# Reordering the layer-0 front jobs: bias-row work moved behind the x transposes and the first query projections

A Trainium2 kernel in raw Bass, reviewed for correctness before it was run.

## The reference

~~~python
import math
import jax, jax.numpy as jnp
from jax import lax
import numpy as np
D_MODEL = 1024
BATCH = 1
SEQ = 256
DEPTH = 2
HEAD_DIM = 64
NUM_BUCKETS = 32
MAX_DISTANCE = 128
N_BIAS_HEADS = 16
A_HEADS = 8
A_KV = 2
A_WINDOW = 128
B_HEADS = 8
B_KV = 2
CMP_BLOCK = 32
CMP_STRIDE = 16
CMP_HIDDEN = 256
SLC_BLOCK = 64
SLC_TOPN = 16
B_WINDOW = 512
C_HEADS = 16
IDX_HEADS = 8
IDX_DIM = 32
C_TOPK_MAX = 256
D_FF = 2816
N_EXPERTS = 8
TOP_K = 2
Q_BLOCK = 128
SLC_Q_CHUNK = 64
ALPHA = (2.0 * DEPTH) ** 0.25
BETA = (8.0 * DEPTH) ** -0.25
LN_EPS = 1e-5
NEG = -1e30
POS_BIG = 1e30
A_Q = A_HEADS * HEAD_DIM
A_KVW = A_KV * HEAD_DIM
B_Q = B_HEADS * HEAD_DIM
B_KVW = B_KV * HEAD_DIM
W_IN0_SIZES = [A_Q, A_KVW, A_KVW, B_Q, 6 * B_KVW, 3 * B_HEADS]
W_IN0_COLS = sum(W_IN0_SIZES)
W_IN1_SIZES = [C_HEADS * HEAD_DIM, HEAD_DIM, HEAD_DIM, IDX_HEADS * IDX_DIM, IDX_DIM, IDX_HEADS]
W_IN1_COLS = sum(W_IN1_SIZES)
CMP_IN = CMP_BLOCK * HEAD_DIM
kernel_name = 'hybrid_swa_nsa_dsa_deepnorm'
f32 = jnp.float32
def _split_cols(x, sizes):
    return jnp.split(x, np.cumsum(sizes)[:-1].tolist(), axis=-1)
def layer_norm(x, g, b):
    xf = x.astype(f32)
    mu = xf.mean(-1, keepdims=True)
    var = jnp.square(xf - mu).mean(-1, keepdims=True)
    return ((xf - mu) * lax.rsqrt(var + LN_EPS) * g + b).astype(x.dtype)
def t5_bucket(dist):
    n = jnp.maximum(dist, 0)
    max_exact = NUM_BUCKETS // 2
    nf = jnp.maximum(n, 1).astype(f32)
    large = max_exact + (jnp.log(nf / max_exact) / math.log(MAX_DISTANCE / max_exact)
                         * (NUM_BUCKETS - max_exact)).astype(jnp.int32)
    large = jnp.minimum(large, NUM_BUCKETS - 1)
    return jnp.where(n < max_exact, n, large)
def swiglu(x, w_gate, w_up, w_down):
    return (jax.nn.silu(x @ w_gate) * (x @ w_up)) @ w_down
def banded_gqa(q, k, v, table, window, sinks):
    Bn, S, G, R, dh = q.shape
    pad = -(-(window - 1) // Q_BLOCK) * Q_BLOCK
    kw = pad + Q_BLOCK
    kp = jnp.pad(k, ((0, 0), (pad, 0), (0, 0), (0, 0)))
    vp = jnp.pad(v, ((0, 0), (pad, 0), (0, 0), (0, 0)))
    ki = jnp.arange(kw)[None, :]
    dist = jnp.arange(Q_BLOCK)[:, None] + pad - ki
    band = (dist >= 0) & (dist < window)
    bias = jnp.transpose(table[t5_bucket(dist)], (2, 3, 0, 1))
    scale = dh ** -0.5
    def one_block(i):
        start = i * Q_BLOCK
        qb = lax.dynamic_slice_in_dim(q, start, Q_BLOCK, axis=1)
        kb = lax.dynamic_slice_in_dim(kp, start, kw, axis=1)
        vb = lax.dynamic_slice_in_dim(vp, start, kw, axis=1)
        s = jnp.einsum('bqgrd,bkgd->bgrqk', qb, kb).astype(f32) * scale + bias
        valid = band & (start - pad + ki >= 0)
        s = jnp.where(valid, s, NEG)
        if sinks is None:
            p = jax.nn.softmax(s, axis=-1)
        else:
            sk = sinks.astype(f32)[None, :, :, None, None]
            m = jnp.maximum(s.max(-1, keepdims=True), sk)
            e = jnp.exp(s - m)
            p = e / (e.sum(-1, keepdims=True) + jnp.exp(sk - m))
        return jnp.einsum('bgrqk,bkgd->bqgrd', p.astype(vb.dtype), vb)
    out = lax.map(one_block, jnp.arange(S // Q_BLOCK))
    return jnp.moveaxis(out, 0, 1).reshape(Bn, S, G, R, dh)
def nsa_compress(kv, pos, w1, w2):
    Bn, S, G, dh = kv.shape
    n_cmp = (S - CMP_BLOCK) // CMP_STRIDE + 1
    idx = jnp.arange(n_cmp)[:, None] * CMP_STRIDE + jnp.arange(CMP_BLOCK)[None, :]
    blocks = kv[:, idx] + pos[:, None, :]
    blocks = jnp.moveaxis(blocks, 3, 2).reshape(Bn, n_cmp, G, CMP_BLOCK * dh)
    return jax.nn.gelu(blocks @ w1) @ w2
def nsa_selected(q, k, v, sel, table):
    Bn, S, G, R, dh = q.shape
    n_keys = sel.shape[-1] * SLC_BLOCK
    kb = k.reshape(Bn, S // SLC_BLOCK, SLC_BLOCK, G, dh).transpose(0, 3, 1, 2, 4)
    vb = v.reshape(Bn, S // SLC_BLOCK, SLC_BLOCK, G, dh).transpose(0, 3, 1, 2, 4)
    tbg = table.transpose(1, 0, 2)
    bi = jnp.arange(Bn)[:, None, None, None]
    gi = jnp.arange(G)[None, :, None, None]
    offs = jnp.arange(SLC_BLOCK)
    scale = dh ** -0.5
    def one_chunk(i):
        start = i * SLC_Q_CHUNK
        qc = lax.dynamic_slice_in_dim(q, start, SLC_Q_CHUNK, axis=1)
        sc = lax.dynamic_slice_in_dim(sel, start, SLC_Q_CHUNK, axis=2)
        kg = kb[bi, gi, sc].reshape(Bn, G, SLC_Q_CHUNK, n_keys, dh)
        vg = vb[bi, gi, sc].reshape(Bn, G, SLC_Q_CHUNK, n_keys, dh)
        kpos = (sc[..., None] * SLC_BLOCK + offs).reshape(Bn, G, SLC_Q_CHUNK, n_keys)
        dist = (start + jnp.arange(SLC_Q_CHUNK))[:, None] - kpos
        valid = (dist >= 0)[:, :, :, None, :]
        bias = jnp.moveaxis(tbg[gi, t5_bucket(dist)], 4, 3)
        s = jnp.einsum('bqgrd,bgqkd->bgqrk', qc, kg).astype(f32) * scale + bias
        p = jax.nn.softmax(jnp.where(valid, s, NEG), axis=-1)
        return jnp.einsum('bgqrk,bgqkd->bqgrd', p.astype(vg.dtype), vg)
    out = lax.map(one_chunk, jnp.arange(S // SLC_Q_CHUNK))
    return jnp.moveaxis(out, 0, 1).reshape(Bn, S, G, R, dh)
def nsa_attention(q, k_cmp, v_cmp, k_slc, v_slc, k_win, v_win, gates, table,
                  cmpk_pos, cmpk_w1, cmpk_w2, cmpv_pos, cmpv_w1, cmpv_w2):
    Bn, S, G, R, dh = q.shape
    scale = dh ** -0.5
    tpos = jnp.arange(S)
    kc = nsa_compress(k_cmp, cmpk_pos, cmpk_w1, cmpk_w2)
    vc = nsa_compress(v_cmp, cmpv_pos, cmpv_w1, cmpv_w2)
    n_cmp = kc.shape[1]
    cmp_end = jnp.arange(n_cmp) * CMP_STRIDE + (CMP_BLOCK - 1)
    dist_c = tpos[:, None] - cmp_end[None, :]
    valid_c = dist_c >= 0
    bias_c = jnp.transpose(table[t5_bucket(dist_c)], (2, 3, 0, 1))
    s_c = jnp.einsum('bsgrd,bngd->bgrsn', q, kc).astype(f32) * scale + bias_c
    p_c = jax.nn.softmax(jnp.where(valid_c, s_c, NEG), axis=-1) * valid_c
    o_cmp = jnp.einsum('bgrsn,bngd->bsgrd', p_c.astype(vc.dtype), vc)
    n_slc = S // SLC_BLOCK
    n_sel = min(SLC_TOPN, n_slc)
    ci = np.arange(n_cmp)[:, None] * CMP_STRIDE
    sj = np.arange(n_slc)[None, :] * SLC_BLOCK
    overlap = np.clip(np.minimum(ci + CMP_BLOCK, sj + SLC_BLOCK) - np.maximum(ci, sj), 0, None) / CMP_BLOCK
    imp = jnp.einsum('bgrsn,nj->bgsj', p_c, jnp.asarray(overlap, dtype=f32))
    blk = jnp.arange(n_slc)
    cur = (tpos // SLC_BLOCK)[:, None]
    forced = (blk == 0) | (blk == cur) | (blk == cur - 1)
    adm = blk * SLC_BLOCK <= tpos[:, None]
    score = jnp.where(forced, POS_BIG, jnp.where(adm, imp, NEG))
    _, sel = lax.top_k(score, n_sel)
    o_slc = nsa_selected(q, k_slc, v_slc, sel, table)
    o_win = banded_gqa(q, k_win, v_win, table, B_WINDOW, None)
    g = jax.nn.sigmoid(gates.astype(f32))[..., None].astype(q.dtype)
    return g[:, :, 0] * o_cmp + g[:, :, 1] * o_slc + g[:, :, 2] * o_win
def dsa_attention(q, k, v, q_idx, k_idx, w_idx, table):
    Bn, S, H, dh = q.shape
    topk = min(C_TOPK_MAX, S // 4)
    scale = dh ** -0.5
    kpos = jnp.arange(S)
    bi = jnp.arange(Bn)[:, None, None]
    w_idx = w_idx.astype(f32)
    def one_block(i):
        start = i * Q_BLOCK
        qb = lax.dynamic_slice_in_dim(q, start, Q_BLOCK, axis=1)
        qib = lax.dynamic_slice_in_dim(q_idx, start, Q_BLOCK, axis=1)
        wib = lax.dynamic_slice_in_dim(w_idx, start, Q_BLOCK, axis=1)
        qpos = start + jnp.arange(Q_BLOCK)
        rel = jax.nn.relu(jnp.einsum('bqhd,bsd->bqhs', qib, k_idx).astype(f32))
        index_score = jnp.einsum('bqh,bqhs->bqs', wib, rel)
        index_score = jnp.where(kpos[None, :] <= qpos[:, None], index_score, NEG)
        _, sel = lax.top_k(index_score, topk)
        kg = k[bi, sel]
        vg = v[bi, sel]
        dist = qpos[:, None] - sel
        valid = (dist >= 0)[:, :, None, :]
        bias = jnp.moveaxis(table[t5_bucket(dist)], 3, 2)
        s = jnp.einsum('bqhd,bqkd->bqhk', qb, kg).astype(f32) * scale + bias
        p = jax.nn.softmax(jnp.where(valid, s, NEG), axis=-1)
        return jnp.einsum('bqhk,bqkd->bqhd', p.astype(vg.dtype), vg)
    out = lax.map(one_block, jnp.arange(S // Q_BLOCK))
    return jnp.moveaxis(out, 0, 1).reshape(Bn, S, H * dh)
def moe_swiglu(x, router, w_gate, w_up, w_down):
    xt = x.reshape(-1, x.shape[-1])
    logits = (xt @ router).astype(f32)
    top_v, top_i = lax.top_k(logits, TOP_K)
    gates = jax.nn.softmax(top_v, axis=-1)
    combine = jnp.sum(jax.nn.one_hot(top_i, N_EXPERTS, dtype=f32) * gates[..., None], axis=1)
    y = jnp.zeros_like(xt)
    for e in range(N_EXPERTS):
        y = y + combine[:, e:e + 1].astype(xt.dtype) * swiglu(xt, w_gate[e], w_up[e], w_down[e])
    return y.reshape(x.shape)
def even_layer(x, rel_bias, w_in, sinks, cmpk_pos, cmpk_w1, cmpk_w2, cmpv_pos, cmpv_w1, cmpv_w2,
               w_out, ln1_g, ln1_b, ffn_gate, ffn_up, ffn_down, ln2_g, ln2_b):
    Bn, S, _ = x.shape
    ra, rb = A_HEADS // A_KV, B_HEADS // B_KV
    qa, ka, va, qb, kvb, gb = _split_cols(x @ w_in, W_IN0_SIZES)
    table_a = rel_bias[:, :A_HEADS].reshape(NUM_BUCKETS, A_KV, ra)
    out_a = banded_gqa(qa.reshape(Bn, S, A_KV, ra, HEAD_DIM), ka.reshape(Bn, S, A_KV, HEAD_DIM),
                       va.reshape(Bn, S, A_KV, HEAD_DIM), table_a, A_WINDOW, sinks.reshape(A_KV, ra))
    kvb = kvb.reshape(Bn, S, 6, B_KV, HEAD_DIM)
    table_b = rel_bias[:, A_HEADS:A_HEADS + B_HEADS].reshape(NUM_BUCKETS, B_KV, rb)
    out_b = nsa_attention(qb.reshape(Bn, S, B_KV, rb, HEAD_DIM),
                          kvb[:, :, 0], kvb[:, :, 1], kvb[:, :, 2], kvb[:, :, 3], kvb[:, :, 4], kvb[:, :, 5],
                          gb.reshape(Bn, S, 3, B_KV, rb), table_b,
                          cmpk_pos, cmpk_w1, cmpk_w2, cmpv_pos, cmpv_w1, cmpv_w2)
    mix = jnp.concatenate([out_a.reshape(Bn, S, A_Q), out_b.reshape(Bn, S, B_Q)], axis=-1)
    x = layer_norm(ALPHA * x + mix @ w_out, ln1_g, ln1_b)
    return layer_norm(ALPHA * x + swiglu(x, ffn_gate, ffn_up, ffn_down), ln2_g, ln2_b)
def odd_layer(x, rel_bias, w_in, w_out, ln1_g, ln1_b, router, exp_gate, exp_up, exp_down, ln2_g, ln2_b):
    Bn, S, _ = x.shape
    q, k, v, qi, ki, wi = _split_cols(x @ w_in, W_IN1_SIZES)
    mix = dsa_attention(q.reshape(Bn, S, C_HEADS, HEAD_DIM), k, v,
                        qi.reshape(Bn, S, IDX_HEADS, IDX_DIM), ki, wi, rel_bias[:, :C_HEADS])
    x = layer_norm(ALPHA * x + mix @ w_out, ln1_g, ln1_b)
    return layer_norm(ALPHA * x + moe_swiglu(x, router, exp_gate, exp_up, exp_down), ln2_g, ln2_b)
def setup_inputs(seed: int = 0) -> dict:
    key = jax.random.key(seed)
    ks = jax.random.split(key, 28)
    def nrm(i, shape, scale):
        return jax.random.normal(ks[i], shape, dtype=jnp.float32) * scale
    d = D_MODEL
    return {
        'x': nrm(0, (BATCH, SEQ, d), 1.0),
        'rel_bias': nrm(1, (NUM_BUCKETS, N_BIAS_HEADS), 0.3),
        'l0_w_in': nrm(2, (d, W_IN0_COLS), d ** -0.5),
        'l0_sinks': nrm(3, (A_HEADS,), 0.5),
        'l0_cmpk_pos': nrm(4, (CMP_BLOCK, HEAD_DIM), 0.1),
        'l0_cmpk_w1': nrm(5, (CMP_IN, CMP_HIDDEN), CMP_IN ** -0.5),
        'l0_cmpk_w2': nrm(6, (CMP_HIDDEN, HEAD_DIM), CMP_HIDDEN ** -0.5),
        'l0_cmpv_pos': nrm(7, (CMP_BLOCK, HEAD_DIM), 0.1),
        'l0_cmpv_w1': nrm(8, (CMP_IN, CMP_HIDDEN), CMP_IN ** -0.5),
        'l0_cmpv_w2': nrm(9, (CMP_HIDDEN, HEAD_DIM), CMP_HIDDEN ** -0.5),
        'l0_w_out': nrm(10, (A_Q + B_Q, d), BETA * (A_Q + B_Q) ** -0.5),
        'l0_ln1_g': 1.0 + nrm(11, (d,), 0.01),
        'l0_ln1_b': nrm(12, (d,), 0.01),
        'l0_ffn_gate': nrm(13, (d, D_FF), d ** -0.5),
        'l0_ffn_up': nrm(14, (d, D_FF), d ** -0.5),
        'l0_ffn_down': nrm(15, (D_FF, d), BETA * D_FF ** -0.5),
        'l0_ln2_g': 1.0 + nrm(16, (d,), 0.01),
        'l0_ln2_b': nrm(17, (d,), 0.01),
        'l1_w_in': nrm(18, (d, W_IN1_COLS), d ** -0.5),
        'l1_w_out': nrm(19, (C_HEADS * HEAD_DIM, d), BETA * (C_HEADS * HEAD_DIM) ** -0.5),
        'l1_ln1_g': 1.0 + nrm(20, (d,), 0.01),
        'l1_ln1_b': nrm(21, (d,), 0.01),
        'l1_router': nrm(22, (d, N_EXPERTS), d ** -0.5),
        'l1_exp_gate': nrm(23, (N_EXPERTS, d, D_FF), d ** -0.5),
        'l1_exp_up': nrm(24, (N_EXPERTS, d, D_FF), d ** -0.5),
        'l1_exp_down': nrm(25, (N_EXPERTS, D_FF, d), BETA * D_FF ** -0.5),
        'l1_ln2_g': 1.0 + nrm(26, (d,), 0.01),
        'l1_ln2_b': nrm(27, (d,), 0.01),
    }
def reference(x, rel_bias, l0_w_in, l0_sinks, l0_cmpk_pos, l0_cmpk_w1, l0_cmpk_w2, l0_cmpv_pos,
              l0_cmpv_w1, l0_cmpv_w2, l0_w_out, l0_ln1_g, l0_ln1_b, l0_ffn_gate, l0_ffn_up, l0_ffn_down,
              l0_ln2_g, l0_ln2_b, l1_w_in, l1_w_out, l1_ln1_g, l1_ln1_b, l1_router, l1_exp_gate,
              l1_exp_up, l1_exp_down, l1_ln2_g, l1_ln2_b):
    layer_params = (
        (l0_w_in, l0_sinks, l0_cmpk_pos, l0_cmpk_w1, l0_cmpk_w2, l0_cmpv_pos, l0_cmpv_w1, l0_cmpv_w2,
         l0_w_out, l0_ln1_g, l0_ln1_b, l0_ffn_gate, l0_ffn_up, l0_ffn_down, l0_ln2_g, l0_ln2_b),
        (l1_w_in, l1_w_out, l1_ln1_g, l1_ln1_b, l1_router, l1_exp_gate, l1_exp_up, l1_exp_down,
         l1_ln2_g, l1_ln2_b),
    )
    for i in range(DEPTH):
        if i % 2 == 0:
            x = even_layer(x, rel_bias, *layer_params[i])
        else:
            x = odd_layer(x, rel_bias, *layer_params[i])
    return x
_drawn_inputs = setup_inputs
def setup_inputs(seed=0):
    import zlib
    import numpy as np
    out = dict(_drawn_inputs(seed))
    spreads = {}
    factors = {'l0_sinks': 8.0,
     'l0_cmpk_pos': 8.0,
     'l0_cmpv_pos': 4.576,
     'l0_ln1_g': 3.309,
     'l0_ln1_b': 3.2,
     'l0_ln2_g': 3.213,
     'l0_ln2_b': 3.327,
     'l1_ln1_g': 3.657,
     'l1_ln1_b': 4.549,
     'l1_ln2_g': 5.595,
     'l1_ln2_b': 6.234}
    for name, (base, spread) in spreads.items():
        noise = np.random.default_rng([zlib.crc32(name.encode()), seed]).standard_normal(out[name].shape)
        drawn = base * np.exp(spread * noise) if base else spread * noise
        out[name] = __import__('jax').numpy.asarray(drawn.astype(out[name].dtype))
    for name, factor in factors.items():
        out[name] = (out[name] * factor).astype(out[name].dtype)
    return out
~~~

## The kernel before

This version passed the check below.

Parts that the change does not touch are left out, as marked.

~~~python
import math
from contextlib import ExitStack
import numpy as np
import concourse.bass as bass
from concourse import mybir
F32 = mybir.dt.float32
F32R = mybir.dt.float32r
I32 = mybir.dt.int32
ALU = mybir.AluOpType
ACT = mybir.ActivationFunctionType
AX = mybir.AxisListType
P = 128
S = 256
TT = S // P
D = 1024
KD = D // P
DH = 64
F = 2816
FC = 256
NC = F // FC
NE = 8
CAP = P
HALF = 512
NB = 32
N_CMP = 15
CMP_HID = 256
CMP_PAIRS = 16
TOPK = S // 4
ALPHA = (2.0 * 2) ** 0.25
EPS = 1e-5
SCALE = DH ** -0.5
INV_SCALE = 8.0
NEG = -1e30
TAKEN = -3e38
MAXDIST = 128
# ... lines 36 to 39 left out
W_FLOATS = 16576
RING = 4
UP_SLOT = (0, 1, 2, 3, 0, 1, 2, 0, 3, 1, 2)
HI_BUF = (0, 1, 2, 3) * 4 + (0, 1, 2) * 2
DN_SLOT = tuple(q % RING for q in range(NC))
GU = KD * 2 * FC
DN = (FC // P) * D
C_ID, C_FLIP, C_UP, C_IOTA, C_TRI, C_ROW, C_BD = 0, 128, 256, 384, 640, 704, 705
C_COLS = 713
VEC = 384
# ... lines 50 to 61 left out
def build(nc, t, out, scratch):
    with ExitStack() as ctx:
        def sb(name, shape, dt=F32):
            return ctx.enter_context(nc.sbuf_tensor(name, shape, dt))
# ... lines 66 to 72 left out
        def sem(name):
            return ctx.enter_context(nc.semaphore(name))
        W = area("W", [P, W_FLOATS])
# ... lines 76 to 111 left out
        ps = [ctx.enter_context(nc.psum_tensor(f"ps{i}", [P, HALF], F32)) for i in range(8)]
# ... lines 113 to 121 left out
        g1 = gu[1]
        onehot = g1[0:NB, 0:VEC]
        negvec = g1[0:16, VEC:2 * VEC]
        rvec = g1[0:16, 2 * VEC:3 * VEC]
        posrow = g1[0:16, 1152:1408]
        vcbd = g1[0:120, 0:512]
# ... lines 128 to 145 left out
        blk = dn[3][:, 1024:1984].rearrange("p (v i n) -> p v i n", v=2, i=CMP_PAIRS)
        qaT, qbT = qbuf[:, 0:4, :], qbuf[:, 4:8, :]
        kaT, ksT, kwT = kvbuf[:, 0, :], kvbuf[:, 1, :], kvbuf[:, 2, :]
        lnp = qbuf[:, :, :].rearrange("p (a h) s -> p a (h s)", a=2)
        sg = kvbuf[:, 0:2, :]
# ... lines 151 to 155 left out
        moe_up_hi = [part(f"moe_up_hi{i}", over, first, DN)
                     for i, (over, first) in enumerate((("W", 0), ("W", DN), ("x", 0), ("xT", 0)))]
        dn_hi = [part("ffn_dn_hi", "gu3", 0, 2 * DN), part("moe_dn_hi", "W", GU, 2 * DN)]
        xTh = part("xT_hi", "xT", 0, KD * S)[:, :].rearrange("p (k s) -> p k s", k=KD)
        xTl = part("xT_lo", "W", KD * W1_COLS, KD * S)[:, :].rearrange("p (k s) -> p k s", k=KD)
        hTh = part("hT_hi", "W", 15424, 512)[:, :].rearrange("p (b s q) -> p b s q", b=2, s=2)
# ... lines 162 to 182 left out
        wr = W[:, 12288:12352].rearrange("p (k e) -> p k e", e=8)
        ones = W[:, 12352:12480]
        ld_x, ld_cst, ld_vec, ld_pos, ld_w2, ld_w1, ld_flat = [sem(n) for n in (
            "ld_x", "ld_cst", "ld_vec", "ld_pos", "ld_w2", "ld_w1", "ld_flat")]
        ld_win = [sem(f"ld_win_part{i}") for i in range(4)]
        ld_wout, ld_win1, ld_lnp, ld_wr, rvec_stored = [sem(n) for n in (
            "ld_wout", "ld_win1", "ld_lnp", "ld_wr", "rvec_stored")]
        gu_loaded = [sem(f"gu_loaded{i}") for i in range(RING)]
        dn_loaded = [sem(f"dn_loaded{i}") for i in range(RING)]
        gu_used, dn_used = sem("gu_used"), sem("dn_used")
        front_pe, front_v, front_a = sem("front_pe"), sem("front_v"), sem("front_a")
        t8a_made, vec_step = sem("t8a_made"), sem("vec_step")
        blk_made, cmp_pe, cmp_v, cmp_a = sem("blk_made"), sem("cmp_pe"), sem("cmp_v"), sem("cmp_a")
        w_added = sem("w_added")
        gates_exp, gates_made = sem("gates_exp"), sem("gates_made")
        at = [{n: sem(f"at{layer}_{n}") for n in (
            "scores", "biased", "negmax", "sink_arg", "exp", "sink_exp", "pt", "pt_v", "pt_a", "o", "o_out")} for layer in range(2)]
        lnx = [{n: sem(f"ln{i}_{n}") for n in ("var", "sd", "x")} for i in range(4)]
        tr = [{n: sem(f"tr{i}_{n}") for n in ("pe", "v", "a")} for i in range(5)]
        outp = [sem("outp0"), sem("outp1")]
        ffn_g0, ffn_silu, ffn_h, ffn_t, ffn_hTh, ffn_hTl = [sem(n) for n in (
            "ffn_g0", "ffn_silu", "ffn_h", "ffn_t", "ffn_hTh", "ffn_hTl")]
        hi_made, lo_made, gu_first_used = sem("hi_made"), sem("lo_made"), sem("gu_first_used")
        ffn_out0 = sem("ffn_out0")
        xT_hi, xT_lo, x_hi, x_lo = sem("xT_hi"), sem("xT_lo"), sem("x_hi"), sem("x_lo")
        pr_pe, pr_v, pr_a = sem("pr_pe"), sem("pr_v"), sem("pr_a")
        idx_pe, idx_relu, idx_acc, idx_causal, idx_sel, ts_made = [sem(n) for n in (
            "idx_pe", "idx_relu", "idx_acc", "idx_causal", "idx_sel", "ts_made")]
        logits_pe, logits_v, route_exp, mask_made, rank_pe, route_done, moe_ones = [sem(n) for n in (
            "logits_pe", "logits_v", "route_exp", "mask_made", "rank_pe", "route_done", "moe_ones")]
        moe_silu, moe_h, moe_t, moe_hTh, moe_hTl = [sem(n) for n in (
            "moe_silu", "moe_h", "moe_t", "moe_hTh", "moe_hTl")]
        pick_made, gathered, xg_a, xg_v = [sem(n) for n in ("pick_made", "gathered", "xg_a", "xg_v")]
        pickT_pe, pickT_a, ye_a, ye_v, scattered, y_added = [sem(n) for n in (
            "pickT_pe", "pickT_a", "ye_a", "ye_v", "scattered", "y_added")]
        stored = sem("stored")
        front = [("rvec",), ("pos",)] + [("xT", j) for j in range(4)]
        front += [("colsA", qaT, j, QA0 + P * j, 0) for j in range(4)] + [("cols", kaT, KA0, 0)]
        front += [("colsA", qbT, j, QB0 + P * j, 1) for j in range(4)]
        front += [("cmp", kv, P * kv, 2) for kv in range(2)]
        front += [("cols", ksT, KS0, 3), ("cols", kwT, KW0, 3)]
        front += [("v", tt) for tt in range(TT)] + [("flip", j) for j in range(8)]
        NF = len(front)
        def v_jobs(n):
            return (n + 1) // 2
        def a_jobs(n):
            return n // 2
        units0 = [(kind, qt, g) for kind in "ASW" for qt in range(2) for g in range(2)]
        units1 = [("C", qt, c) for qt in range(2) for c in range(4)]
        def heads_of(u):
            kind, qt, g = u
            return [4 * g, 4 * g + 2, 4 * g + 1, 4 * g + 3] if kind == "C" else list(range(4 * g, 4 * g + 4))
        proj1 = [("qi", 0), ("qi", 1), ("ki",), ("v", 0), ("v", 1), ("k",)] + [("q", m) for m in range(8)]
        NP1, N_FIRST = len(proj1), 6
        CMP_DONE = {"hidden": 1, "z": 5, "gelu": 10, "kv": 13, "centred": 17, "coef": 21, "turned": 22,
                    "taken0": 23, "mixed0": 24, "mixed1": 26}
        FFN_PARTS = 3 * NC
        def ffn_up_part(c, h):
            return 3 * c + h + 1 if c else h + 1
        def ffn_dn_part(c):
            return 3 * c + 3
        def moe_parts(e):
            return FFN_PARTS + 7 + 3 * NC * e
        def moe_up_part(e, q, h):
            return moe_parts(e) + 3 * (q - 3) + h + 2
        def moe_dn_part(e, q, last):
            return moe_parts(e) + (3 * (NC - 3) + q - (NC - 3) if last and q >= NC - 2 else 3 * q - 2)
        def moe_buffer_chunks(e, q):
            if q < 2:
                e, q = e - 1, q + NC
            n = NC * e + (q - 1 if q < NC else 2 * NC - q)
            return max(n, 0) if isinstance(n, int) else n
        def wait_for_chunks(eng, sem, n):
            if not isinstance(n, int) or n > 0:
                eng.wait_ge(sem, n)
        block = ctx.enter_context(nc.Block())
        @block.sync
        def _(sp):
            w = t["l0_w_in"].rearrange("(k p) c -> p k c", p=P)
            sp.dma_start(cst[:, :], t["consts"]).then_inc(ld_cst, 16)
            sp.dma_start(x[:, :, :], t["x"][0].rearrange("(a p) d -> p a d", p=P)).then_inc(ld_x, 16)
            for i in range(4):
                if i == 2:
                    sp.dma_start(w_cmp, t["l0_w_cmp"].rearrange("(k p) c -> p k c", p=P)).then_inc(ld_win[2], 16)
                    continue
                a, b = (0, QB0, 0, KS0)[i], (QB0, KS0, 0, W0_COLS)[i]
                sp.dma_start(w_in0[:, :, a:b], w[:, :, a:b]).then_inc(ld_win[i], 16)
                if i == 1:
                    sp.wait_ge(front_v, 1)
                    sp.dma_start(scratch, rvec).then_inc(rvec_stored, 16)
                    sp.wait_ge(rvec_stored, 16)
                    src = bass.AP(scratch.tensor, scratch.offset, [[1, P], [VEC, 16], [1, S]])
                    sp.dma_start(flat_T, src).then_inc(ld_flat, 16)
            sp.dma_start(w1k, t["l0_cmpk_w1"].rearrange("(i p) n -> p i n", p=P)).then_inc(ld_w1, 16)
            sp.dma_start(w1v, t["l0_cmpv_w1"].rearrange("(i p) n -> p i n", p=P)).then_inc(ld_w1, 16)
            sp.wait_ge(front_pe, NF)
            for q in range(NC):
                if q == 1:
                    sp.wait_ge(tr[1]["pe"], 4)
                if q >= 2:
                    sp.wait_ge(gu_used, q - 1)
                sp.dma_start(gu[q % 2][:, :], t["l0_ffn_gate_up"][q]).then_inc(gu_loaded[q % 2], 16)
                if q in (3, 5, 7, 9):
                    sp.wait_ge(outp[0], 4)
                    k = slice(q - 3, q - 1)
                    w = t["l1_w_in"].rearrange("(k p) c -> p k c", p=P)
                    sp.dma_start(w_in1[:, k, :], w[:, k, :]).then_inc(ld_win1, 16)
                if q >= 2:
                    sp.wait_ge(dn_used, q - 1)
                sp.dma_start(dn[q % 2][:, :], t["l0_ffn_down"][q]).then_inc(dn_loaded[q % 2], 16)
            def weights(name, e, q):
                w = t[name][bass.ds(e, 1)] if not isinstance(e, int) else t[name][e:e + 1]
                return w.rearrange("o c p n -> (o c) p n")[q]
            def load_up(e, count, q):
                s = UP_SLOT[q]
                if isinstance(count, int) and count == 0 and q < RING:
                    if s < 2:
                        sp.wait_ge(gu_used, NC if (NC - 1) % 2 == s else NC - 1)
                    else:
                        sp.wait_ge(dn_used, NC)
                else:
                    sp.wait_ge(gu_used, chunks_before(UP_SLOT, count + 1, q))
                sp.dma_start(gu[s][:, :], weights("l1_exp_gate_up", e, q)).then_inc(gu_loaded[s], 16)
            def load_down(e, count, q):
                s = DN_SLOT[q]
# ... lines 308 to 347 left out
        def _(pool):
            pool.wait_ge(front_v, v_jobs(NF))
            pool.wait_ge(front_a, a_jobs(NF))
            nc.gpsimd.affine_select(out=T8a[:, :, 0:P], in_=T8[:, 0:8, 0:P], pattern=[[0, 8], [1, P]],
                                    compare_op=ALU.is_gt, fill=INV_SCALE * NEG, base=0,
                                    channel_multiplier=-1).then_inc(t8a_made, 1)
            nc.gpsimd.tensor_copy(T8a[:, :, P:S], T8[:, 0:8, P:S]).then_inc(t8a_made, 1)
# ... lines 355 to 360 left out
            for i, (_, qt, c) in enumerate(units1):
# ... lines 362 to 366 left out
                nc.gpsimd.tensor_tensor(dst, T8[:, 4 * c:4 * c + 4, S - wk:S], rep(sel[:, qt, 0:wk], 4),
                                        ALU.add).then_inc(ts_made, 1)
        def copy_front(eng, copy, j, ready):
            bank, job = ps[j % 8], front[j]
            eng.wait_ge(front_pe, j + 1)
            kind = job[0]
            if kind == "pos":
                copy(pos2, bank[:, 0:32].rearrange("p (v i) -> p v i", v=2)).then_inc(ready, 1)
            elif kind == "xT":
                copy(xT[:, 2 * job[1]:2 * job[1] + 2, :], bank[:, :].rearrange("p (k s) -> p k s", k=2))\
                    .then_inc(ready, 1)
            elif kind == "colsA":
                copy(job[1][:, job[2], :], bank[:, 0:S]).then_inc(ready, 1)
            elif kind == "cols":
                copy(job[1], bank[:, 0:S]).then_inc(ready, 1)
            elif kind == "cmp":
# ... lines 383 to 412 left out
        def copy_tr(eng, copy, i, j, ready):
            eng.wait_ge(tr[i]["pe"], j + 1)
            copy(of_bank(xT, j), ps[j][:, :].rearrange("p (k s) -> p k s", k=4)).then_inc(ready, 1)
        @block.scalar
        def _(act):
            def copy(dst, src):
                return nc.scalar.copy(dst, src)
            act.dma_start(relb, t["rel_bias"]).then_inc(ld_vec, 16)
            act.dma_start(onehot, t["vecs"][:, 0:VEC]).then_inc(ld_vec, 16)
            act.dma_start(negvec, t["vecs"][0:16, VEC:2 * VEC]).then_inc(ld_vec, 16)
            act.dma_start(posrow[:, 0:P], t["l0_cmpk_pos"].rearrange("(i j) d -> i (j d)", j=2)).then_inc(ld_pos, 16)
            act.dma_start(posrow[:, P:2 * P], t["l0_cmpv_pos"].rearrange("(i j) d -> i (j d)", j=2))\
# ... lines 425 to 428 left out
            for j in range(1, NF, 2):
                copy_front(act, copy, j, front_a)
            act.wait_ge(front_pe, NF)
            act.dma_start(w_out, t["l0_w_out"].rearrange("(k p) c -> p k c", p=P)).then_inc(ld_wout, 16)
            act.wait_ge(front_v, v_jobs(NF))
            act.wait_ge(front_a, a_jobs(NF))
            nc.scalar.activation(gates, gates, ACT.Exp, scale=-1.0).then_inc(gates_exp, 1)
            def exps(a, units, i):
# ... lines 437 to 628 left out
                moe_hi_up(first, 2, 0)
                moe_hT_step(first, 0)
                moe_hi_up(first, 2, 1)
                moe_silu_step(first, 1)
                with act.Fori(first, first + NE - 1) as e:
                    expert(e, False)
                expert(first + NE - 1, True)
            act.wait_ge(lnx[2]["x"], TT)
            for tt in range(TT):
                copy(xh[:, tt, :], x[:, tt, :]).then_inc(x_hi, 1)
            moe_hi_up(0, 0, 0)
            moe_hi_up(0, 0, 1)
            act.wait_ge(logits_v, 1)
            nc.scalar.activation(comb, comb, ACT.Exp).then_inc(route_exp, 1)
            moe_pass(0)
            act.wait_ge(route_done, 1)
            over = act.value_load(overflow[0:1, 0:1], min_val=0, max_val=S)
            with act.If(over > CAP):
                moe_pass(1)
            for tt in range(TT):
                layer_norm_sd(3, tt)
        @block.vector
        def _(dve):
            steps = [0]
            def link(ins):
                steps[0] += 1
                ins.then_inc(vec_step, 1)
                dve.wait_ge(vec_step, steps[0])
            def note(ins):
                steps[0] += 1
                ins.then_inc(vec_step, 1)
            def copy(dst, src):
                return nc.vector.tensor_copy(dst, src)
            v = nc.vector
            link(v.memset(kcbd, 0.0))
            link(v.memset(csc, INV_SCALE * NEG))
            dve.wait_ge(front_pe, 1)
            dve.wait_ge(ld_vec, 48)
            v.scalar_tensor_tensor(out=rvec, in0=ps[0][0:16, 0:VEC], scalar=INV_SCALE, in1=negvec,
                                   op0=ALU.mult, op1=ALU.add).then_inc(front_v, 1)
            for j in range(2, NF, 2):
                copy_front(dve, copy, j, front_v)
            dve.wait_ge(front_v, v_jobs(NF))
            dve.wait_ge(front_a, a_jobs(NF))
            for kv in range(2):
                for half in range(2):
                    src = kt2[:, kv].rearrange("p g (n i two) -> p i g n two", i=8, two=2)
                    src = src[:, :, :, half:half + N_CMP, 0]
                    dst = blk[:, kv, 8 * half:8 * half + 8, :].rearrange("p i (g n) -> p i g n", g=2)
                    pos = rep_last(pos2[:, kv, 8 * half:8 * half + 8], N_CMP)
                    for g in range(2):
                        v.tensor_tensor(dst[:, :, g, :], src[:, :, g, :], pos, ALU.add)\
                            .then_inc(blk_made, 1)
            dve.wait_ge(gates_exp, 1)
            link(v.tensor_scalar(gates, gates, 1.0, None, ALU.add))
            v.reciprocal(gates, gates).then_inc(gates_made, 1)
            def bias_scores(a, units, i):
                u = units[i]
                kind, qt, g = u
                wk = P * (qt + 1)
                dve.wait_ge(a["scores"], i + 1)
                if i >= 2:
                    dve.wait_ge(a["exp"], 4 * (i - 1))
                if i >= 4:
                    dve.wait_ge(a["pt"], i - 3)
                if kind == "A" and i < 4:
                    if qt:
                        dve.wait_ge(t8a_made, 2)
                    if i == 0:
                        dve.wait_ge(ld_w2, 48)
                if kind == "C":
                    dve.wait_ge(ts_made, i + 1)
                for s, h in enumerate(heads_of(u)):
                    if kind == "A":
                        bias = T8a[:, h, :] if qt else T8[:, h, P:S]
                    elif kind == "C":
                        bias = ts8[:, i % 2, (h - 4 * g) * wk:(h - 4 * g + 1) * wk]
                    else:
# ... lines 707 to 709 left out
                    v.tensor_tensor_reduce(out=s_sb[:, i % 4, s, 0:wk], in0=src, in1=bias, scale=SCALE, scalar=init,
                                           op0=ALU.add, op1=ALU.max, accum_out=mx[:, i % 2, s:s + 1])\
                        .then_inc(a["biased"], 1)
                dve.wait_ge(a["biased"], 4 * (i + 1))
                v.tensor_scalar(neg[:, i % 2, :], mx[:, i % 2, :], -1.0, None, ALU.mult).then_inc(a["negmax"], 1)
                if kind == "A":
                    dve.wait_ge(a["negmax"], i + 1)
                    if i >= 2:
                        dve.wait_ge(a["sink_exp"], i - 1)
                    v.tensor_tensor(sk[:, i % 2, :], sinks[:, 4 * g:4 * g + 4], neg[:, i % 2, :], ALU.add)\
                        .then_inc(a["sink_arg"], 1)
            def pt_copy(a, units, i):
# ... lines 722 to 727 left out
            def mix_out(a, units, i):
# ... lines 729 to 731 left out
                if kind == "A":
                    dve.wait_ge(a["sink_exp"], i + 1)
                    link(v.tensor_tensor(cf, sums[:, i % 4, :], ske[:, i % 4, :], ALU.add))
                    link(v.reciprocal(cf, cf))
                else:
                    link(v.reciprocal(cf, sums[:, i % 4, :]))
                if kind in "SW":
                    dve.wait_ge(gates_made, 1)
                    br = 8 * (1 if kind == "S" else 2) + 4 * g
                    link(v.tensor_tensor(cf, cf, gates[:, qt, br:br + 4], ALU.mult))
                dve.wait_ge(a["o"], i + 1)
                src = ps[6][:, 0:S].rearrange("p (h d) -> p h d", h=4)
                cfb = rep_last(cf, DH)
                if kind == "C":
                    dst = mix[:, qt, S * g:S * (g + 1)].rearrange("p (r f d) -> p f r d", r=2, f=2)
                    v.tensor_tensor(dst, src.rearrange("p (f r) d -> p f r d", f=2),
                                    cfb.rearrange("p (f r) d -> p f r d", f=2), ALU.mult).then_inc(a["o_out"], 1)
                    return
                base = (0 if kind == "A" else HALF) + S * g
                dst = mix[:, qt, base:base + S].rearrange("p (h d) -> p h d", h=4)
                if kind == "W":
                    tmp = otmp.rearrange("p (h d) -> p h d", h=4)
                    v.tensor_tensor(tmp, src, cfb, ALU.mult).then_inc(a["o_out"], 1)
                    dve.wait_ge(a["o_out"], i + 1)
                    v.tensor_tensor(dst, dst, tmp, ALU.add).then_inc(w_added, 1)
                    dve.wait_ge(w_added, i - 7)
                else:
                    v.tensor_tensor(dst, src, cfb, ALU.mult).then_inc(a["o_out"], 1)
            cn = [0]
            def cstep(ins):
# ... lines 762 to 764 left out
            def cmp_step(k):
# ... lines 766 to 768 left out
                elif k == 1:
                    dve.wait_ge(cmp_pe, 2)
                    cstep(copy(gel[:, 0, :], ps[7][:, 0:120]))
                    cstep(v.tensor_tensor(gel[:, 1, :], gel[:, 0, :], gel[:, 0, :], ALU.mult))
                    cstep(v.tensor_scalar(gel[:, 2, :], gel[:, 1, :], 0.044715, 1.0, ALU.mult, ALU.add))
                    cstep(v.tensor_tensor(gel[:, 2, :], gel[:, 2, :], gel[:, 0, :], ALU.mult))
                elif k == 2:
                    dve.wait_ge(cmp_a, 1)
                    cstep(v.tensor_scalar(gel[:, 4, :], gel[:, 3, :], 1.0, None, ALU.add))
                    cstep(v.reciprocal(gel[:, 4, :], gel[:, 4, :]))
                    cstep(v.tensor_tensor(gel[:, 5, :], gel[:, 4, :], gel[:, 0, :], ALU.mult))
                    src = gel[:, 5, 60:120].rearrange("p (f n) -> p f n", f=2)
                    dst = hidv.rearrange("p f (r n) -> p f r n", r=4)
                    for f in range(2):
                        cstep(copy(dst[:, f], rep(src[:, f, :], 4)))
                elif k == 3:
# ... lines 785 to 787 left out
                    cstep(v.tensor_tensor(vcbd.rearrange("p (h d) -> p h d", h=8), rep(ps[7][0:120, DH:2 * DH], 8),
                                          rep_last(bdmask[0:120, :], DH), ALU.mult))
                elif k == 4:
                    dve.wait_ge(cmp_pe, 4)
# ... lines 792 to 795 left out
                    cstep(v.tensor_tensor(sc[:, 0, :, :, 0:7], src[:, 0, :, :, 0:7],
                                          bias[:, :, :, P + first::16], ALU.add))
                    cstep(v.tensor_tensor(sc[:, 1], src[:, 1], bias[:, :, :, first::16], ALU.add))
                    sc3 = csc.rearrange("p (h n) -> p h n", n=N_CMP)
                    cstep(v.tensor_reduce(cmp_m, sc3, AX.X, ALU.max))
# ... lines 801 to 822 left out
            CMP_AT = {2: 0, 3: 1, 5: 2, 6: 3, 7: 4, 9: 5, 10: 6, 11: 7, 12: 8}
# ... lines 824 to 840 left out
            def layer_norm(i, z, tt):
# ... lines 842 to 844 left out
                r1 = rstd[:, tt:tt + 1]
                v.tensor_scalar(r1, mv[:, tt, 1:2], EPS, None, ALU.add).then_inc(lnx[i]["var"], 1)
                if tt == 0:
                    dve.wait_ge(ld_lnp, 32 * (i + 1))
# ... lines 849 to 852 left out
                v.scalar_tensor_tensor(out=z[:, tt, :], in0=z[:, tt, :], scalar=r1, in1=lnp[:, 1, :],
                                       op0=ALU.mult, op1=ALU.add).then_inc(lnx[i]["x"], 1)
            def low(dst, src, hi):
                return v.tensor_tensor(dst, src, hi.bitcast(F32), ALU.subtract)
            def lo_up(slot, hi, h, count):
                dve.wait_ge(hi_made, count)
                cols = slice(h * DN, (h + 1) * DN)
                low(gu_lo[slot][:, cols], gu[slot][:, cols], hi[:, :]).then_inc(lo_made, 1)
            def lo_dn(slot, which, buf, count):
                dve.wait_ge(hi_made, count)
# ... lines 863 to 900 left out
            for j in range(0, N_FIRST, 2):
                copy_p1(dve, copy, j, pr_v)
            dve.wait_ge(pr_v, v_jobs(N_FIRST))
            dve.wait_ge(pr_a, a_jobs(N_FIRST))
            for qt in range(TT):
                wk = P * (qt + 1)
# ... lines 907 to 920 left out
            for qt in range(TT):
# ... lines 922 to 924 left out
                for _ in range(TOPK // 8):
                    link(v.max(m8, sc))
                    link(v.match_replace(sc, m8, sc, TAKEN))
                v.tensor_scalar(sel[:, qt, 0:wk], sc, -2e38, INV_SCALE * NEG, ALU.is_gt, ALU.mult).then_inc(idx_sel, 1)
            n1 = len(units1)
            for i in range(n1 + 3):
# ... lines 931 to 958 left out
            link(v.tensor_tensor(e8, e8, tri, ALU.mult))
            link(v.tensor_tensor(r8, r8, e8, ALU.add))
            link(v.tensor_reduce(rank, r8, AX.X, ALU.add))
            v.tensor_scalar(mask, rank, 1.5, None, ALU.is_lt).then_inc(mask_made, 1)
            dve.wait_ge(mask_made, 1)
            dve.wait_ge(route_exp, 1)
            link(v.tensor_tensor(comb, comb, mask, ALU.mult))
            link(v.tensor_reduce(s1, comb, AX.X, ALU.add))
            link(v.reciprocal(s1, s1))
            link(v.tensor_tensor(comb, comb, rep_last(s1, 8), ALU.mult))
            dve.wait_ge(rank_pe, 1)
            link(copy(rank, ps[5][:, 0:16].rearrange("p (a e) -> p a e", a=2)))
# ... lines 971 to 973 left out
            def make_picks(e, base):
                col = slice(e, e + 1) if isinstance(e, int) else bass.ds(e, 1)
                for tt in range(TT):
                    v.tensor_scalar(pick[:, tt, :], iota[:, base:base + P], rank[:, tt, col], mask[:, tt, col],
                                    ALU.is_equal, ALU.mult).then_inc(pick_made, 1)
            def moe_lo_up(e, q, h):
                lo_up(UP_SLOT[q % NC], moe_up_hi[HI_BUF[2 * (q % NC) + h]], h, moe_up_part(e, q, h))
# ... lines 981 to 986 left out
            def moe_h_step(e, q):
# ... lines 988 to 990 left out
                v.tensor_tensor(hh[:, c % 2, :], sg[:, c % 2, :], ps[3 if c == 0 else c % 2][:, FC:2 * FC],
                                ALU.mult).then_inc(moe_h, 1)
            def take_xg(e):
                for i in range(2):
# ... lines 995 to 997 left out
            def take_ye(e):
                for half in range(2):
                    dve.wait_ge(ye_a, 2 * e + half + 1)
                    cols = slice(half * HALF, (half + 1) * HALF)
                    low(yel[:, cols], ps[4 + half][:, :], yeh[:, cols]).then_inc(ye_v, 1)
            def add_scattered(e, ex):
                col = slice(ex, ex + 1) if isinstance(ex, int) else bass.ds(ex, 1)
                for n, bank in enumerate((6, 7, 4, 5)):
# ... lines 1006 to 1008 left out
                    v.scalar_tensor_tensor(out=dst, in0=ps[bank][:, :], scalar=comb[:, tt, col], in1=dst,
                                           op0=ALU.mult, op1=ALU.add).then_inc(y_added, 1)
            def expert(e, ex, base, last):
                for q in range(2, NC + 2):
# ... lines 1013 to 1032 left out
            def moe_pass(n):
# ... lines 1034 to 1037 left out
                if n == 0:
                    for tt in range(TT):
                        v.tensor_scalar(y[:, tt, :], x[:, tt, :], ALPHA, None, ALU.mult).then_inc(y_added, 2)
                else:
                    lo_up(0, moe_up_hi[HI_BUF[0]], 0, made + 1)
# ... lines 1043 to 1053 left out
                    expert(e + first if n else e, e, base, False)
                expert(first + NE - 1, NE - 1, base, True)
                dve.wait_ge(y_added, 4 * NE * (n + 1) + 4)
            dve.wait_ge(vec_step, steps[0])
            moe_pass(0)
            dve.wait_ge(route_done, 1)
            over = dve.value_load(overflow[0:1, 0:1], min_val=0, max_val=S)
            with dve.If(over > CAP):
                moe_pass(1)
            for tt in range(TT):
                layer_norm(3, y, tt)
        @block.tensor
        def _(pe):
            mm = nc.tensor.matmul
            def over_k(dst, lhsT, rhs):
                for k in range(KD):
                    last = mm(dst, lhsT(k), rhs(k), start=(k == 0), stop=(k == KD - 1))
                return last
            def transposes(i, src, tt):
                for r in range(2):
                    for k in range(4):
                        last = nc.tensor.transpose(ps[2 * tt + r][:, k * P:(k + 1) * P],
                                                   src[:, tt, (4 * r + k) * P:(4 * r + k + 1) * P], ident)
                    last.then_inc(tr[i]["pe"], 1)
            def transposed(i, tt):
                pe.wait_ge(tr[i]["a"], 3 if tt else 2)
                if tt:
                    pe.wait_ge(tr[i]["v"], 1)
            pe.wait_ge(ld_cst, 16)
            seen = set()
            for j, job in enumerate(front):
                kind, bank = job[0], ps[j % 8]
                if j >= 8:
                    pe.wait_ge(front_v if j % 2 == 0 else front_a, (j - 8) // 2 + 1)
                if kind in ("colsA", "cols", "cmp", "v") and "xT" not in seen:
                    seen.add("xT")
                    pe.wait_ge(front_v, v_jobs(6))
                    pe.wait_ge(front_a, a_jobs(6))
                piece = job[-1] if kind in ("colsA", "cols", "cmp") else 3 if kind == "v" else None
                if piece is not None and piece not in seen:
                    seen.add(piece)
                    pe.wait_ge(ld_win[piece], 16)
                if kind == "rvec":
                    pe.wait_ge(ld_vec, 48)
                    last = mm(bank[0:16, 0:VEC], relb, onehot, start=True, stop=True)
                elif kind == "pos":
                    pe.wait_ge(ld_pos, 32)
                    for n in range(2):
                        last = nc.tensor.transpose(bank[:, 16 * n:16 * n + 16], posrow[:, P * n:P * n + P],
                                                   ident[0:16, 0:16])
                elif kind == "xT":
                    pe.wait_ge(ld_x, 16)
                    for kk in range(2):
                        for tt in range(TT):
                            n = 2 * kk + tt
                            last = nc.tensor.transpose(bank[:, n * P:(n + 1) * P],
                                                       x[:, tt, (2 * job[1] + kk) * P:(2 * job[1] + kk + 1) * P],
                                                       ident)
                elif kind in ("colsA", "cols"):
                    c = job[-2]
                    last = over_k(bank[:, 0:S], lambda k: w_in0[:, k, c:c + P], lambda k: xT[:, k, :])
                elif kind == "cmp":
                    c = job[2]
                    last = over_k(bank[:, 0:S], lambda k: w_cmp[:, k, c:c + P], lambda k: xT[:, k, :])
                elif kind == "v":
                    tt = job[1]
                    for at_col, c, n in ((0, VA0, P), (P, VS0, P), (2 * P, VW0, P + 24)):
                        last = over_k(bank[:, at_col:at_col + n], lambda k: xT[:, k, tt * P:(tt + 1) * P],
                                      lambda k: w_in0[:, k, c:c + n])
                elif kind == "flip":
                    pe.wait_ge(ld_flat, 16)
                    last = mm(bank[:, :], flip, flat_T[:, 2 * job[1]:2 * job[1] + 2, :], start=True, stop=True)
                last.then_inc(front_pe, 1)
            pe.wait_ge(front_v, v_jobs(NF))
            pe.wait_ge(front_a, a_jobs(NF))
            def scores(a, units, i):
                kind, qt, g = units[i]
# ... lines 1131 to 1134 left out
                for s in order:
# ... lines 1136 to 1139 left out
                    else:
                        r = slice(DH * g, DH * g + DH)
                        q = (qaT if kind == "A" else qbT)[r, s, qt * P:(qt + 1) * P]
                        k = {"A": kaT, "S": ksT, "W": kwT}[kind][r, 0:wk]
                    last = mm(ps[2 * (i % 2) + s // 2][:, (s % 2) * S:(s % 2) * S + wk], q, k, start=True, stop=True)
                last.then_inc(a["scores"], 1)
# ... lines 1146 to 1210 left out
            def out_proj(i, tt):
                pe.wait_ge(ld_wout, 16 * (i + 1))
                transposed(2 * i + 1, tt)
                for half in range(2):
                    over_k(ps[4 + 2 * tt + half][:, :], lambda k: xT[:, k, tt * P:(tt + 1) * P],
                           lambda k: w_out[:, k, half * HALF:(half + 1) * HALF]).then_inc(outp[i], 1)
            CMP_AT = {0: 0, 1: 1, 3: 2, 5: 3, 6: 4, 9: 5, 11: 6, 12: 7}
# ... lines 1218 to 1303 left out
            def index_scores():
                pe.wait_ge(pr_v, v_jobs(N_FIRST))
                pe.wait_ge(pr_a, a_jobs(N_FIRST))
                for qt in range(TT):
                    wk = P * (qt + 1)
# ... lines 1309 to 1313 left out
            for j, job in enumerate(proj1):
# ... lines 1315 to 1327 left out
                last.then_inc(pr_pe, 1)
            pe.wait_ge(pr_a, a_jobs(N_FIRST) + NP1 - N_FIRST)
            n1 = len(units1)
            for i in range(n1 + 3):
# ... lines 1332 to 1484 left out
def kernel(**inputs):
# ... lines 1486 to 1491 left out
    t = {n: nc.dram_tensor(f"in_{n}", a.shape, mybir.dt.from_np(a.dtype), kind="ExternalInput").ap()
         for n, a in arrays.items()}
    out = nc.dram_tensor("out", (1, S, D), F32, kind="ExternalOutput").ap()
    scratch = nc.dram_tensor("bias_rows", (16, VEC), F32, kind="Internal").ap()
# ... lines 1496 to 1499 left out
~~~

## The change

The front phase should start on the x transposes and the layer-0 query projections rather than on the small bias-row and position jobs. The `rvec` and `pos` jobs therefore move to places 8 and 9 of `front`. The SP queue issues every piece of the input weights before it stops to store `rvec` and to load the skewed `flat_T`. Waits and bank choices that assumed `rvec` was job 0 now follow its place in the list.

~~~diff
--- before.py
+++ after.py
@@ -215,10 +215,11 @@
         pick_made, gathered, xg_a, xg_v = [sem(n) for n in ("pick_made", "gathered", "xg_a", "xg_v")]
         pickT_pe, pickT_a, ye_a, ye_v, scattered, y_added = [sem(n) for n in (
             "pickT_pe", "pickT_a", "ye_a", "ye_v", "scattered", "y_added")]
         stored = sem("stored")
-        front = [("rvec",), ("pos",)] + [("xT", j) for j in range(4)]
-        front += [("colsA", qaT, j, QA0 + P * j, 0) for j in range(4)] + [("cols", kaT, KA0, 0)]
+        front = [("xT", j) for j in range(4)]
+        front += [("colsA", qaT, j, QA0 + P * j, 0) for j in range(4)]
+        front += [("rvec",), ("pos",), ("cols", kaT, KA0, 0)]
         front += [("colsA", qbT, j, QB0 + P * j, 1) for j in range(4)]
         front += [("cmp", kv, P * kv, 2) for kv in range(2)]
         front += [("cols", ksT, KS0, 3), ("cols", kwT, KW0, 3)]
         front += [("v", tt) for tt in range(TT)] + [("flip", j) for j in range(8)]
@@ -266,10 +267,10 @@
                     sp.dma_start(w_cmp, t["l0_w_cmp"].rearrange("(k p) c -> p k c", p=P)).then_inc(ld_win[2], 16)
                     continue
                 a, b = (0, QB0, 0, KS0)[i], (QB0, KS0, 0, W0_COLS)[i]
                 sp.dma_start(w_in0[:, :, a:b], w[:, :, a:b]).then_inc(ld_win[i], 16)
-                if i == 1:
-                    sp.wait_ge(front_v, 1)
+                if i == 3:
+                    sp.wait_ge(front_v, v_jobs(front.index(("rvec",)) + 1))
                     sp.dma_start(scratch, rvec).then_inc(rvec_stored, 16)
                     sp.wait_ge(rvec_stored, 16)
                     src = bass.AP(scratch.tensor, scratch.offset, [[1, P], [VEC, 16], [1, S]])
                     sp.dma_start(flat_T, src).then_inc(ld_flat, 16)
@@ -661,14 +662,16 @@
                 return nc.vector.tensor_copy(dst, src)
             v = nc.vector
             link(v.memset(kcbd, 0.0))
             link(v.memset(csc, INV_SCALE * NEG))
-            dve.wait_ge(front_pe, 1)
-            dve.wait_ge(ld_vec, 48)
-            v.scalar_tensor_tensor(out=rvec, in0=ps[0][0:16, 0:VEC], scalar=INV_SCALE, in1=negvec,
-                                   op0=ALU.mult, op1=ALU.add).then_inc(front_v, 1)
-            for j in range(2, NF, 2):
-                copy_front(dve, copy, j, front_v)
+            for j in range(0, NF, 2):
+                if front[j] == ("rvec",):
+                    dve.wait_ge(front_pe, j + 1)
+                    dve.wait_ge(ld_vec, 48)
+                    v.scalar_tensor_tensor(out=rvec, in0=ps[j % 8][0:16, 0:VEC], scalar=INV_SCALE, in1=negvec,
+                                           op0=ALU.mult, op1=ALU.add).then_inc(front_v, 1)
+                else:
+                    copy_front(dve, copy, j, front_v)
             dve.wait_ge(front_v, v_jobs(NF))
             dve.wait_ge(front_a, a_jobs(NF))
             for kv in range(2):
                 for half in range(2):
@@ -1086,10 +1089,10 @@
                 if j >= 8:
                     pe.wait_ge(front_v if j % 2 == 0 else front_a, (j - 8) // 2 + 1)
                 if kind in ("colsA", "cols", "cmp", "v") and "xT" not in seen:
                     seen.add("xT")
-                    pe.wait_ge(front_v, v_jobs(6))
-                    pe.wait_ge(front_a, a_jobs(6))
+                    pe.wait_ge(front_v, v_jobs(4))
+                    pe.wait_ge(front_a, a_jobs(4))
                 piece = job[-1] if kind in ("colsA", "cols", "cmp") else 3 if kind == "v" else None
                 if piece is not None and piece not in seen:
                     seen.add(piece)
                     pe.wait_ge(ld_win[piece], 16)
~~~

## The check

The check is the build for the chip, then a run in the instruction-level simulator with its race detector on. The run must end, and the outputs must be finite and agree with the reference within bounds. The ways it can end:

A. it passes
B. a data race: two accesses to the same memory (SBUF, PSUM or DRAM) that nothing orders, a PSUM bank conflict among them
C. a semaphore race: a wait that different increments can meet, or an increment or clear that is not ordered with a wait and can change what the wait sees
D. deadlock or hang: instructions wait on each other for ever, whether the build finds the cycle, the simulator stops, or the run times out
E. NaN or inf turns up in an output or on the way
F. wrong values: finite, but they differ from the reference by more than the check allows
G. a read of memory that was never written or still holds another tile's data, or an access out of bounds
H. the build refuses the kernel: no space, an operand or instruction that the hardware rules do not allow, or a check of the builder such as low-precision accumulation
I. the chip stops the program with an error

## The review, before the run

**Job numbering.** The old order was rvec 0, pos 1, xT 2–5, qa 6–9 and ka 10. The new order is xT 0–3, qa 4–7, rvec 8, pos 9 and ka 10. Jobs 10–28 keep their index, bank and engine, and NF stays 29. rvec is still even (VectorE) and pos still odd (ScalarE). Every xT and qa job also keeps its parity, so no copy changes engine.

**PSUM banks.** rvec goes to `ps[8 % 8]`, bank 0, which job 0 used.
- PE waits for `front_v` ≥ (8-8)//2+1 = 1, which is the copy of job 0.
- VectorE reads `ps[j % 8][0:16, 0:VEC]`, the same bank, after `front_pe` ≥ 9.
- The next user of bank 0 is job 16. It waits for `front_v` ≥ 5, the fifth VectorE job (0, 2, 4, 6, 8), which is rvec.
- pos goes to bank 1 after `front_a` ≥ 1 (job 1). Job 17 waits for `front_a` ≥ 5, which is job 9.

Both jobs overwrite the columns that are read back, so old bank contents do not matter.

**xT readiness.** The first colsA job waits for `v_jobs(4)` = 2 and `a_jobs(4)` = 2. These are jobs 0, 2 and jobs 1, 3, exactly the four transposes. Keeping 6 here would have deadlocked: job 4 would wait for its own copy.

**VectorE loop.** `range(0, NF, 2)` covers 15 jobs, one increment each, and `v_jobs(29)` = 15. `front[j] == ("rvec",)` differs at the first string, so no access pattern is compared. `ld_vec` ≥ 48 matches the three loads: relb, onehot and negvec.

**SP.** `front.index(("rvec",))` is 8 and `v_jobs(9)` is 5, so the store follows the write of `rvec`. `i == 3` is reached, because only `i == 2` takes the `continue`. The scratch write is still awaited through `rvec_stored` before the skewed read, and flips still wait for `ld_flat`.

**Deadlock.** SP now stops after all four weight pieces are issued. To reach rvec, PE needs only `ld_cst`, `ld_x`, `ld_win[0]` and `ld_vec`. All are issued earlier or on the ScalarE queue. The w1 loads come after this stop, and no front job reads them.

**Least trusted place: an ordering that goes away.** Previously `w_cmp` and the last part of `w_in0` were issued after `front_v` ≥ 1 and `rvec_stored`. Jobs 15–20 were thus ordered after the DRAM store of `rvec`. Now they may run while that store reads `g1[0:16, 2 * VEC:3 * VEC]`. Job 15's ScalarE copy is not even ordered after the VectorE rvec instruction, since job 14 only needs `front_v` ≥ 4. This would be a race if a destination of jobs 15–20 overlapped rvec in gu1, or if job 15's overlapped negvec.
- ksT and kwT are in `kvbuf`.
- `vcbd`, the overlay of g1 that is shown, is written in compression step 3, after all front jobs and hence after `ld_flat`.
- `blk` is in dn3. The place of `kt2`, the v tiles and gates is not shown, but nothing suggests the rvec columns.
- `w_cmp` needs 2048 columns. If it lay over columns 0–1151 of g1 it would also cover posrow, and the old code did not order that load after posrow's read.

The opposite moves are safe. `flat_T` and the w1 loads now start after more progress than before. xT and qa copies now precede the rvec and pos reads, whose sources in gu1 they do not touch. The place of `relb` is not shown.

**Numerics.** Every product has the same operands and order of accumulation. Shapes and dtypes are unchanged.

Chances: A 90, B 4, C 1, D 2, E 0.5, F 1, G 0.5, H 0.5, I 0.5.

Forecast: A

## The result

The version passed the check.

## Which parts matter

Each of these was run through the same check:

- the change without its part at lines 270 to 271 (from `if i == 1:`) of the kernel before: read memory that it had not written, or went out of bounds ("RuntimeError: Attempt to read data for sbuf tensor gu1 (id: 8) accessed memory that's uninitialized")
- the change without its part at lines 665 to 670 (from `dve.wait_ge(front_pe, 1)`) of the kernel before: read memory that it had not written, or went out of bounds ("RuntimeError: Attempt to read data for sbuf tensor xT (id: 17) accessed memory that's uninitialized")
- the change without its part at lines 1090 to 1091 (from `pe.wait_ge(front_v, v_jobs(6))`) of the kernel before: deadlocked ("DeadlockException: Deadlock detected! / simulate(): machine quiescent with 19 timeline(s) still parked — deadlock: /   core 0 I-2256: parked on SemWait { wait: SyncWait { sync_type: semaphore, id: 126, ant_name: Some("front_pe"), wait_mode: sem_ge_imm, wait_value: Some(5), wait_reg: None }, receive_overhead_ns: 7 }")

## Why

**Place in the list against semaphore value.** Moving `rvec` from job 0 to job 8 changes what each early count means. VectorE takes the even jobs and adds one to `front_v` for each, so the first four counts are the copies of jobs 0, 2, 4 and 6, and the fifth is `rvec`. Three places relied on the old numbering, and a run with each left out shows that each correction is needed.

**SP store of the bias rows.** The new wait is `sp.wait_ge(front_v, v_jobs(front.index(("rvec",)) + 1))`, which is `v_jobs(9)` = 5.
- With the old `sp.wait_ge(front_v, 1)`, the copy of job 0 meets the wait. `sp.dma_start(scratch, rvec)` may then read the slice of `gu[1]` before VectorE has written it.
- The run without this part failed on a read of uninitialized `gu1`. Of the visible readers of that tensor in the front phase, the matmul and the scaling wait for `ld_vec`, and the `pos` transposes for `ld_pos`. That leaves the store.
- That run undid both the value and the move from `i == 1` to `i == 3`. By count the value is what matters: at `i == 1`, a wait for 5 needs only weight piece 0, already issued, so it should end. Not run.

**VectorE loop.** The new loop starts at job 0 and handles `rvec` at its own index, from `ps[j % 8]`. The old code made `rvec` from bank 0 once job 0 and the `ld_vec` loads were done and began copying at job 2. Job 0 is now an x transpose, so `xT[:, 0:2, :]` would never be copied. `front_v` would still reach 2 (the early `rvec`, then job 2), and the first projection would read the missing quarter. The run failed on uninitialized `xT`, as this predicts.

**PE wait before the projections.** `v_jobs(4)` and `a_jobs(4)` are 2 and 2: jobs 0, 2 and jobs 1, 3, the four transposes. With 6 the values are 3 and 3.
- In code order, PE's wait for `front_v` ≥ 3 stands before the matmuls of job 4. VectorE's wait for `front_pe` ≥ 5 stands before its copy of job 4, which is the third increment of `front_v`.
- PE holds the fifth increment of `front_pe` and VectorE the third of `front_v`, so each waits for the other.
- The run deadlocked with a wait on `front_pe` for 5. In `copy_front` that value is j = 4.

**Bank reuse.** `rvec` takes bank 0 after `front_v` ≥ 1 and `pos` takes bank 1 after `front_a` ≥ 1. Jobs 16 and 17 wait for 5 on the matching semaphore, so each bank is read before it is written again. A fixed `ps[0]` in the new loop would still be right at j = 8, since 8 % 8 = 0; at a place that is not a multiple of 8 it would read the wrong bank. Not run.

**The order that went away.** `w_cmp` and the last piece of `w_in0` are no longer issued after the store, so jobs 15 to 20 may overlap it. The passing run with the race detector shows no conflicting access. `W_FLOATS` = 16576 = 8 × 2072, the reference's column count, which fits `w_in0` lying in `W`, apart from `gu[1]`.

**Not settled.** The allocations of `w_cmp`, `kt2` and `relb` are in lines left out, so their separation rests on the pass. No run left out the list reordering alone, and none shows whether the new order is faster.

## On a chip

The pass gives no timing on a chip, so any gain from issuing the weight pieces earlier is unmeasured (nothing shown). The DRAM round trip through `scratch` rests on `sp.wait_ge(rvec_stored, 16)` before the skewed read. The Trainium skill's page "DMA: Bandwidth & Descriptors" says that the full increment, and not a shared queue, is what orders such a pair.

## The review in hindsight

The forecast was right. The deciding step was renumbering the jobs and recomputing each wait: `v_jobs(9)` = 5 at the store, and 2 and 2 before the projections.

The sentence "Keeping 6 here would have deadlocked: job 4 would wait for its own copy" is what the run without that part showed.

For the SP and VectorE parts, the review showed that the new code is right but did not say what the old lines would have done. Both follow from the same numbers: `front_v` ≥ 1 is now job 0's copy, and a loop from 2 skips the first quarter of `xT`.

Its least trusted place, the overlap of the store with jobs 15 to 20, was a fair suspicion. Part of it had to rest on allocations in lines left out, and the passing race detector closed it.

## What to carry to other kernels

When jobs in a shared list are reordered, recompute every wait that counts completions by position: a semaphore value says how many jobs are done, not which. A stale value can be too low, so a reader runs before its writer, or too high, so a job waits for its own copy; the runs above show both. Check also each loop bound that skips a job handled specially, because the skipped index may now hold a job that needs the ordinary path. Deriving the value from the job's index, as with `front.index(("rvec",))`, keeps the wait tied to the job as long as its index stays even; at an odd index the job would fall to ScalarE and `front_v` would not count it.
